# A change to a kernel

A Trainium2 kernel in raw Bass. Each change is traced through the code before it is run; then its result is given, and at the end why.

## The inputs

From the reference program:

~~~python
D_MODEL = 1024
BATCH = 1
SEQ = 256
DEPTH = 2
D_NSA = 512
D_LRU = 512
D_CONV = 512
D_MIX = D_NSA + D_LRU + D_CONV
HEAD_DIM = 64
N_HEADS = D_NSA // HEAD_DIM
N_KV = 2
N_REP = N_HEADS // N_KV
KV_W = N_KV * HEAD_DIM
L_CMP = 32
S_CMP = 16
CMP_HIDDEN = 256
L_SLC = 64
K_SEL = 16
WINDOW = 512
Q_BLOCK = 128
N_BRANCH = 3
ROPE_THETA = 10000.0
LRU_BLOCKS = 8
LRU_BLOCK_W = D_LRU // LRU_BLOCKS
LRU_CONV = 4
LRU_C = 8.0
CONV_K = 31
EPS = 1e-6
NEG = -1e30
FORCE = 1e4
COL_SIZES = (D_NSA, KV_W, KV_W, KV_W, KV_W, KV_W, KV_W, N_HEADS * N_BRANCH,
             D_NSA, D_LRU, D_LRU, D_CONV, D_CONV, D_CONV)
N_IN = D_NSA * 2 + KV_W * 6 + N_HEADS * N_BRANCH + D_LRU * 2 + D_CONV * 3
DEPTH_2 = 1
GRID_W = 64
CTX_LEN = 256
N_MOD = 6
MLA_HEADS = 4
MLA_Q_RANK = 256
MLA_KV_RANK = 128
MLA_NOPE = 128
MLA_ROPE = 64
MLA_V = 128
MLA_QK = MLA_NOPE + MLA_ROPE
ROPE_AXIS = MLA_ROPE // 2
ROPE_BASE = 10000.0
ML_HEADS = 4
ML_QK = 64
ML_V = 128
ML_CHUNK = 64
CONV_W = 3
PEER_HEADS = 8
def setup_inputs(seed=0):
    out = dict(first_inputs(seed))
    for name, value in second_inputs(seed + 1).items():
        if name != "x":
            out[name + "_2"] = value
    return out
def setup_inputs(seed=0):
    import zlib
    import numpy as np
    out = dict(_drawn_inputs(seed))
    spreads = {}
    factors = {'norm_g': 3.872,
     'b_gate': 8.0,
     'cmp_pos': 8.0,
     'lru_b_a': 8.0,
     'lru_b_i': 8.0,
     'conv_dw_b': 3.957,
     'conv_ln_g': 6.725,
     'conv_ln_b': 7.409,
     'final_g': 2.676,
     'b_ada_2': 5.685,
     'g_norm1_2': 8.0,
     'g_cq_2': 8.0,
     'g_ckv_2': 8.0,
     'g_qn_2': 8.0,
     'g_kn_2': 8.0,
     'b_igate_2': 64.0,
     'g_mlstm_2': 64.0,
     'g_norm2_2': 29.051}
    for name, (base, spread) in spreads.items():
        noise = np.random.default_rng([zlib.crc32(name.encode()), seed]).standard_normal(out[name].shape)
        drawn = base * np.exp(spread * noise) if base else spread * noise
        out[name] = __import__('jax').numpy.asarray(drawn.astype(out[name].dtype))
    for name, factor in factors.items():
        out[name] = (out[name] * factor).astype(out[name].dtype)
    return out
~~~

## The kernel

This version passes the check below. Parts that the changes do not touch are left out, as marked.

~~~python
from contextlib import ExitStack
import numpy as np
import concourse.bass as bass
from concourse import mybir
F32 = mybir.dt.float32
I32 = mybir.dt.int32
U32 = mybir.dt.uint32
ALU = mybir.AluOpType
ACT = mybir.ActivationFunctionType
AX = mybir.AxisListType
MUL, ADD, SUB, MAX, MIN = ALU.mult, ALU.add, ALU.subtract, ALU.max, ALU.min
P = 128
T = 256
NT = T // P
D = 1024
KT = D // P
# ... lines 17 to 32 left out
ML_H, ML_QK, ML_V = 4, 64, 128
# ... lines 34 to 39 left out
SIDE = 32
PEER_H, N_KEYS, TOPK = 8, 128, 16
SLOTS = PEER_H * TOPK
# ... lines 43 to 45 left out
def constants():
# ... lines 47 to 56 left out
    parts["cmp_one"] = ok.astype(float).reshape(P, -1)
    parts["blocks"] = (np.arange(P)[:, None] // CMP_PAD == np.arange(HEADS)[None]).astype(float)
    inv = (np.float32(10000.0) ** (-np.arange(0, HD, 2, dtype=np.float32) / np.float32(HD)))
    parts["inv_freq"] = np.broadcast_to(inv, (P, HD // 2))
    half = ROPE2 // 4
# ... lines 62 to 65 left out
    parts["fold"] = (np.arange(P)[:, None] % SIDE == np.arange(P)[None] % SIDE).astype(float)
    parts["iota"] = np.broadcast_to(np.arange(TOPK), (P, TOPK))
    at, where = 0, {}
# ... lines 69 to 72 left out
SIGNALS = {
    "x_normed_by_dve": ("rms_inverse", "xn_ready", "block_inverse", "block_normed", "scale1_ready", "m_inverse",
                        "x_mixed", "h2_normed", "x_scaled", "x_final", "h2_filled_by_dve"),
# ... lines 76 to 95 left out
class Events:
# ... lines 97 to 104 left out
    def tell(self, ins, name, *key, by=1):
        sem = self.sem(name)
        ins.then_inc(sem, by)
        if name.endswith("_emptied"):
            return sem, self.table[(name, *key)]
        count = SEMAPHORE.get(name, name)
        self.value[count] += by
        assert not key or (name, *key) not in self.table, (name, key)
        self.table[(name, *key)] = self.value[count]
        return sem, self.value[count]
    def at(self, name, *key):
        return self.sem(name), self.counted[(name, *key)] if self.counted else 1
# ... lines 117 to 119 left out
        self.newest, self.met = None, {}
    def wait_ge(self, sem, value):
        if self.met.get(sem.name, 0) < value:
            self.engine.wait_ge(sem, value)
            self.met[sem.name] = value
# ... lines 125 to 127 left out
    def mark(self, ins, tell=None):
# ... lines 129 to 135 left out
    def turn(self, out, a, ident, tell=None):
# ... lines 137 to 139 left out
class Vector(Runs):
    def tt(self, out, a, b, op, tell=None, settled=True):
        if settled:
            self.settle()
        return self.mark(self.engine.tensor_tensor(out, a, b, op), tell)
    def ts(self, out, a, s1, op0, s2=None, op1=None, tell=None, settled=True):
        if settled:
            self.settle()
        if s2 is None:
            return self.mark(self.engine.tensor_scalar(out, a, s1, None, op0), tell)
        return self.mark(self.engine.tensor_scalar(out, a, s1, s2, op0, op1), tell)
    def stt(self, out, a, s, b, op0, op1, tell=None, settled=True):
        if settled:
            self.settle()
        return self.mark(self.engine.scalar_tensor_tensor(out, a, s, b, op0, op1), tell)
    def copy(self, out, a, tell=None, settled=True):
        if settled:
            self.settle()
        return self.mark(self.engine.tensor_copy(out, a), tell)
    def inverse(self, out, a, tell=None):
        self.settle()
        return self.mark(self.engine.reciprocal(out, a), tell)
    def total(self, out, a, op, tell=None):
        self.settle()
        return self.mark(self.engine.tensor_reduce(out, a, AX.X, op), tell)
    def fill(self, out, value, tell=None):
        return self.mark(self.engine.memset(out, value), tell)
    def scan(self, out, a, b, init, op0, op1, tell=None, settled=True):
        if settled:
            self.settle()
        return self.mark(self.engine.tensor_tensor_scan(out, a, b, init, op0, op1), tell)
    def with_total(self, out, a, b, scale, init, op0, op1, total, tell=None):
        self.settle()
        return self.mark(self.engine.tensor_tensor_reduce(out, a, b, scale, init, op0, op1, total), tell)
class Scalar(Runs):
    def f(self, out, a, func, tell=None, settled=True, **kw):
        if settled:
            self.settle()
        return self.mark(self.engine.activation(out, a, func, **kw), tell)
    def copy(self, out, a, tell=None):
# ... lines 180 to 182 left out
    def tt(self, out, a, b, op, tell=None):
        self.settle()
        return self.mark(self.engine.tensor_tensor(out, a, b, op), tell)
    def copy(self, out, a, tell=None):
# ... lines 187 to 191 left out
class Banks:
    def __init__(self, events, pe, tiles):
        self.events, self.pe, self.tiles = events, pe, tiles
        self.turns, self.newest = [0] * len(tiles), -1
# ... lines 196 to 198 left out
    def take(self, *key):
# ... lines 200 to 204 left out
        self.events.table[("bank of", *key)] = bank
        self.events.table[(f"bank{bank}_emptied", *key)] = self.turns[bank]
        return self.tiles[bank]
    def leave(self, bank):
        self.pe.wait_ge(self.events.sem(f"bank{bank}_emptied"), self.turns[bank])
    def where(self, key):
        return self.events.table[("bank of", *key)]
    def tile(self, *key):
        return self.tiles[self.where(key)]
    def filled(self, *key):
        return (f"bank{self.where(key)}_filled", *key)
    def emptied(self, *key):
        return (f"bank{self.where(key)}_emptied", *key)
class Core:
    def __init__(self, nc, counted):
        self.nc = nc
        ev = self.events = Events(nc, counted)
        self.at = ev.at
# ... lines 223 to 226 left out
        self.sp = Sync(ev, nc.sync, "sp_done")
        tiles = [nc.alloc_psum_tensor(f"bank{i}", [P, 512], F32)[:] for i in range(8)]
        self.banks = Banks(ev, self.pe, tiles)
        self.held = tiles[4:]
    def full(self, *key):
        return self.at(*self.banks.filled(*key))
    def taken(self, *key):
        return self.at(*self.banks.emptied(*key))
# ... lines 235 to 246 left out
def first_memory(nc, stack, cond):
# ... lines 248 to 250 left out
    for name, shape in (
            ("hT", [P, KT, T]), ("xn", [P, NT, D]), ("fa", [P, FT, T]), ("fb", [P, FT, T]), ("fc", [P, FT, T]),
# ... lines 253 to 278 left out
LAYER_WEIGHTS = (
# ... lines 280 to 284 left out
    ("out2", (1, 0), ("out12", 1, 1), 4, D), ("adaA", (3, 1), ("ada", 0), KT, 512), ("out1", (2, 3), ("out12", 1, 1), 4, D),
    ("adaB", (3, 1), ("ada", 1), KT, 512), ("out0", (0, 2), ("out0", 1, 1), 4, D), ("adaC", (3, 1), ("ada", 2), KT, 512),
# ... lines 287 to 291 left out
def weight(m, l, name):
# ... lines 293 to 295 left out
    return view, (f"weights{buffer}_in", l, name)
# ... lines 297 to 315 left out
    for half in range(2):
# ... lines 317 to 321 left out
def kept_busy(c, K, bank, *widths):
    for width in widths:
        c.pe.mm(bank[:, 0:width], K["ident"], K["wide"][:, 0:width])
# ... lines 325 to 346 left out
    act.f(root, inverse, ACT.Sqrt, tell=("block_root", name, tt))
def block_normed(c, block, x, name, tt):
# ... lines 349 to 351 left out
    mean_inverse(dve, inverse, total, D, ("block_inverse", name, tt))
# ... lines 353 to 357 left out
        src, to = (block["ctx"], block["ctx"]) if name == "ctx" else (x, block["xn"])
# ... lines 359 to 361 left out
    for half in range(2):
# ... lines 363 to 373 left out
def block_filled(c, block, name, tt):
    dve, cond = c.dve, c.cond
    to, a = (block["hT_ctx"], 1) if name == "ctx" else (block["hT"], 0)
    for half in range(2):
        dve.wait_ge(*c.full("blockT", name, tt, half))
        for k in range(4):
            kt = 4 * half + k
            dve.ts(to[:, kt, tt * P:tt * P + P], c.banks.tile("blockT", name, tt, half)[:, k * P:k * P + P],
                   cond["scale1"][:, a, kt:kt + 1], MUL, cond["mod"][:, kt, a:a + 1], ADD, settled=False,
# ... lines 383 to 390 left out
def block_loads(c, block, A):
    c.sp.wait_ge(*c.taken("pw", DEPTH - 1, 2))
    c.sp.load(block["ctx"], A["ctx_2"].rearrange("b (t p) d -> p (b t) d", p=P), "ctx_in", 0)
    c.sp.load(block["fin_g"], A["final_g"].rearrange("(o n) -> o n", o=1).to_broadcast([P, D]), "fin_g_in", 0)
def first_tensor(c, m, block, K, l):
    pe, at, take, filled = c.pe, c.at, c.banks.take, c.banks.filled
    ident, hT, mixT, cond = K["ident"], m["hT"], m["mixT"], m["cond"]
    qT, kT, vr, S, PT, O = m["qT"], m["kT"], m["vr"], m["S"], m["PT"], c.held
    def by_feature(name, ch):
        view, landed = weight(m, l, name)
# ... lines 401 to 406 left out
    def by_token(name, tt, n=WIDE, l=l):
        view, landed = weight(m, l, name)
# ... lines 409 to 471 left out
    def compress(b):
        view, landed = weight(m, l, f"cmp{b}")
# ... lines 474 to 483 left out
        for half in range(2):
# ... lines 485 to 497 left out
        for half in range(2):
# ... lines 499 to 502 left out
        banks = [take("scores", l, u + g) for g in range(KV)]
# ... lines 504 to 509 left out
        banks = [take("c_scores", l, u, g) for g in range(KV)]
# ... lines 511 to 557 left out
    def pointwise(ch):
        view, landed = weight(m, l, "pw2")
        bank = take("pw", l, ch)
        if ch == 0:
            kept_busy(c, K, bank, 256)
# ... lines 563 to 568 left out
    def mix_out(key, parts, tt, n):
        bank = take(key, l, tt, n)
        for i in parts:
            view, landed = weight(m, l, f"out{i}")
            pe.wait_ge(*at(*landed))
            for k in range(4):
                pe.mm(bank[:, :], mixT[:, 4 * i + k, tt * P:tt * P + P], view[:, k, n * 512:n * 512 + 512],
                      start=(i, k) == (parts[0], 0), stop=(i, k) == (parts[-1], 3),
                      tell=filled(key, l, tt, n) if (i, k) == (parts[-1], 3) else None)
    def modulation(j):
        view, landed = weight(m, l, "ada" + "ABCD"[j])
# ... lines 580 to 586 left out
    def modulation_turned(j):
        bank = take("mod", l, j)
        kept_busy(c, K, bank, *((256, 256) if j == 3 else (256,)))
# ... lines 590 to 631 left out
    for step in range(STEPS):
        if step in (4, 16):
            kept_busy(c, K, O[0], 512 if step == 4 else 256)
# ... lines 635 to 640 left out
        if step == 3:
            kept_busy(c, K, O[0], 512, 256)
        if step == 4:
            kept_busy(c, K, O[0], 512, 512, 512)
# ... lines 645 to 659 left out
        if step == X_TURNED_AT:
            kept_busy(c, K, O[0], 512)
# ... lines 662 to 679 left out
def load_weights(c, m, A, l, name):
    sp = c.sp
# ... lines 682 to 689 left out
    view, landed = weight(m, l, name)
    sp.load(view.rearrange("p k n -> p (k n)"), src, *landed)
def load_condition(c, m, A):
    sp, rows = c.sp, m["cond"]["rows"]
# ... lines 694 to 698 left out
def load_rows(c, m, A, l):
    sp, rows, one = c.sp, m["rows"], slice(l, l + 1)
# ... lines 701 to 711 left out
def load_small(c, m, A, l):
    sp, at, one = c.sp, c.at, slice(l, l + 1)
# ... lines 714 to 730 left out
    sp, at = c.sp, c.at
# ... lines 732 to 776 left out
    dve.inverse(out, out, tell=tell)
def first_vector_start(c, m, K):
    dve, at = c.dve, c.at
# ... lines 780 to 782 left out
def positions_vector(c, m, K):
    dve, at = c.dve, c.at
# ... lines 785 to 789 left out
    part2 = float(np.float32(np.round((two_pi - part1) * 2**21) / 2**21))
# ... lines 791 to 793 left out
    for tt in range(NT):
# ... lines 795 to 803 left out
def x_normed(c, m, x, l, tt):
    dve, small = c.dve, m["small"]
    dve.wait_ge(*c.at("x_squares", l, tt))
    mean_inverse(dve, small[:, 2 + tt:3 + tt], small[:, tt:tt + 1], D, ("rms_inverse", l, tt))
    dve.wait_ge(*c.at("rms_ready", l, tt))
    dve.ts(m["xn"][:, tt, :], x[:, tt, :], small[:, 4 + tt:5 + tt], MUL, tell=("xn_ready", l, tt))
def h_filled(c, m, l, tt):
    dve = c.dve
    for half in range(2):
        dve.wait_ge(*c.full("xT", l, tt, half))
        for k in range(4):
            kt = 4 * half + k
            dve.ts(m["hT"][:, kt, tt * P:tt * P + P], c.banks.tile("xT", l, tt, half)[:, k * P:k * P + P],
                   m["gT"][:, kt:kt + 1], MUL, tell=c.banks.emptied("xT", l, tt, half) if k == 3 else None,
                   settled=False)
# ... lines 819 to 822 left out
def first_vector(c, m, block, K, x, l):
    dve, at, emptied = c.dve, c.at, c.banks.emptied
# ... lines 825 to 828 left out
    def taps(out, src, row_w, row_b, first, end, tell=None):
        dve.settle()
        step = {}
        for j in range(first, end):
            for ch in range(FT):
# ... lines 834 to 836 left out
                if j == 0:
                    step[ch] = dve.ts(out[:, ch, :], src[:, ch, 0:T], vec[:, ch, row_w:row_w + 1], MUL,
                                      vec[:, ch, row_b:row_b + 1], ADD, tell=to, settled=False)
                else:
                    step[ch] = dve.stt(out[:, ch, :], src[:, ch, j:j + T], vec[:, ch, row_w + j:row_w + j + 1],
                                       out[:, ch, :], MUL, ADD, tell=to, settled=False)
    def conv_taps(first, end):
        taps(conv, ubuf, ROW_DW, ROW_DWB, first, end, tell=("conv_done", l) if end == DW_TAPS else None)
    def taps_after(*key):
        if key in TAPS_AFTER:
            conv_taps(*TAPS_AFTER[key])
    cos, sin, r1, r2, qr, kr, vr = (m[n] for n in ("cos", "sin", "r1", "r2", "qr", "kr", "vr"))
    def rotate(tt, out, src, g, i, bank_tell=None, tell=None):
# ... lines 850 to 860 left out
        dve.tt(v2, a, s4, MUL, tell=bank_tell)
# ... lines 862 to 864 left out
    def queries(tt, l=l):
# ... lines 866 to 868 left out
    def compressed_rotated(tt, l=l):
# ... lines 870 to 913 left out
        dve.ts(sT, sT, 0.5, MUL, tell=("sT_ready", 0))
# ... lines 915 to 920 left out
    for tt in range(NT):
# ... lines 922 to 943 left out
    taps(xc, lbuf, ROW_LC, ROW_LCB, 0, LRU_TAPS, tell=("xc_ready", l))
# ... lines 945 to 955 left out
    def compressed_scores(u, qt):
        of = slice(qt * CMP_PAD, qt * CMP_PAD + CMP_PAD)
# ... lines 958 to 964 left out
        dve.tt(pc, pc, wide(mc.unsqueeze(2), [P, HEADS, CMP_PAD]), SUB, tell=("c_shifted", l, u))
# ... lines 966 to 1014 left out
    def lru_scan():
        dve.settle()
        for ch in range(FT):
            dve.scan(fc[:, ch, :], fa[:, ch, :], fd[:, ch, :], 0.0, MUL, ADD,
                     tell=("lru_scanned", l) if ch == FT - 1 else None, settled=ch == 0)
# ... lines 1020 to 1032 left out
        dve.tt(conv, conv, wide(mean.unsqueeze(1), [P, FT, T]), SUB, tell=("conv_centred", l))
# ... lines 1034 to 1036 left out
        dve.inverse(inv, inv, tell=("conv_inverse", l))
    def layer_norm_end():
# ... lines 1039 to 1041 left out
        for ch in range(FT):
            dve.ts(conv[:, ch, :], conv[:, ch, :], vec[:, ch, ROW_LNG:ROW_LNG + 1], MUL,
                   vec[:, ch, ROW_LNB:ROW_LNB + 1], ADD, tell=("conv_normed", l) if ch == FT - 1 else None, settled=False)
    def conv_act():
        dve.wait_ge(*at("conv_tanh", l))
        dve.stt(act, act, 1.0, conv, ADD, MUL, tell=("conv_act_ready", l))
# ... lines 1048 to 1051 left out
    def add_out(key, tt, n):
        dve.wait_ge(*full(key, l, tt, n))
        part = x[:, tt, n * 512:n * 512 + 512]
        dve.tt(part, tile(key, l, tt, n)[:, :], part, ADD, tell=emptied(key, l, tt, n), settled=False)
# ... lines 1056 to 1103 left out
    for step in range(STEPS):
# ... lines 1105 to 1121 left out
        if l + 1 == DEPTH:
            for work in BLOCK_NORMS.get(step, ()):
                block_normed(c, block, x, *work)
# ... lines 1125 to 1137 left out
def first_scalar(c, m, block, x, l):
    act, at, emptied = c.act, c.at, c.banks.emptied
# ... lines 1140 to 1143 left out
    half, neg = (m["sc"][:, i * 2 * FT:(i + 1) * 2 * FT].rearrange("p (c l) -> p c l", l=DEPTH)[:, :, l] for i in range(2))
    def squares(l, tt):
        if l:
            act.wait_ge(*c.taken("out0", l - 1, tt, 1))
        else:
            act.wait_ge(*at(f"x{tt}_in", 0))
# ... lines 1150 to 1212 left out
        act.f(fd, fd, ACT.Sqrt, tell=("lru_root", l))
# ... lines 1214 to 1254 left out
    for step in range(STEPS):
# ... lines 1256 to 1272 left out
        if l + 1 == DEPTH:
            for work in BLOCK_NORMS.get(step, ()):
                block_squares(c, block, x, *work)
# ... lines 1276 to 1278 left out
MIX_WEIGHTS = {
# ... lines 1280 to 1282 left out
    "out0": ("wo", 0, 4, D), "out1": ("w0", 0, 4, D), "out1 again": ("wo", 0, 4, D)}
# ... lines 1284 to 1287 left out
SOURCES = [[(0, 1, 2), (0, 1, 2, 3)], [(0, 1, 2, 3), (0, 1, 3)]]
ROWS2 = SIDE + ML_H
def mix_weight(m, name):
    buffer, col, k, n = MIX_WEIGHTS[name]
    view = m[buffer][:, col:col + k * n].rearrange("p (k n) -> p k n", k=k)
    return view, ("mix_ukv_in" if name == "ukv" else f"mix_{buffer}_in", name)
def second_memory(nc, stack):
    def tile(name, shape, dt=F32):
        return stack.enter_context(nc.sbuf_tensor("e_" + name, shape, dt))[:]
    m = {}
    for name, shape, dt in (
            ("h2q", [P, 2, D], F32), ("hT", [P, 2 * KT * T], F32), ("gt2", [P, D], F32), ("w_pq", [P, KT, 2 * P], F32),
# ... lines 1300 to 1306 stand in the diff
    m["rest"], m["hot"] = m["hot"][:, 0:TOPK * TOPK], m["hot"].rearrange("p (a i j) -> p a i j", a=2, i=TOPK)
    return m
def mix_memory(nc, stack, second, cond):
    def tile(name, shape, dt=F32):
        return stack.enter_context(nc.sbuf_tensor("m_" + name, shape, dt))[:]
    m = dict(cond, gt2=second["gt2"])
    first, later = {}, {}
    for name, shape in (("ctx", [P, NT, D]), ("xn", [P, NT, D]), ("w0", [P, 4096]), ("w1", [P, 4096])):
        m[name] = tile(name, shape)
    for name, shape in (("W", [P, 2, 2, TILES, P]), ("mixT", [P, KT, P]), ("o_gate", [P, ML_H * ML_V]),
                        ("qnT", [P, MLA_H, P])):
        first[name] = tile(name + "0", shape)
    for name, shape in (
            ("knT", [P, MLA_H, 2 * T]), ("krT", [P, 2, 2 * T]), ("qrT", [P, 2, T]), ("qnT", [P, MLA_H, P]),
# ... lines 1321 to 1325 left out
    for name, shape in (
            ("wo", [P, 4096]), ("gt1", [P, D]), ("v_ext", [P, TILES, ML_H, ML_V + 1]), ("qk_lat", [P, 4, T + 2]),
# ... lines 1328 to 1334 left out
    m["fin_g"], m["sq"] = second["h2q"][:, 0], second["h2q"][:, 1]
# ... lines 1336 to 1358 left out
    first["xn"], first["sq"] = first["W"].rearrange("p b d s t -> p (b d s t)")[:, 0:D], m["sq"]
# ... lines 1360 to 1362 left out
    later["xn"], later["sq"] = later["W"].rearrange("p b d s t -> p (b d s t)")[:, 0:D], lat[:, 0:D]
# ... lines 1364 to 1368 left out
def mix_tensor(c, m, K):
    pe, at, take, filled = c.pe, c.at, c.banks.take, c.banks.filled
# ... lines 1371 to 1392 left out
    def conv_input(o):
# ... lines 1394 to 1396 left out
        col = (o if o < 4 else o - 2) * P
        for k in range(KT):
            pe.mm(bank[:, 0:T], view[:, k, col:col + P], hTs[o < 4][:, k, :],
# ... lines 1400 to 1430 left out
        for half in range(2):
# ... lines 1432 to 1438 left out
        for half in range(2):
# ... lines 1440 to 1474 left out
    for n in range(last - 1):
        heads_turned(n)
        product(n + 2)
        for work in HEAD_FILL.get(n, ()):
            fill(*work)
# ... lines 1480 to 1484 left out
    kept_busy(c, K, tile.values, 256)
# ... lines 1486 to 1488 left out
    for h in range(MLA_H):
# ... lines 1490 to 1498 left out
        for work in TILE_FILL.get(h, ()):
            fill(*work)
# ... lines 1501 to 1504 left out
        for work in TILE_LATE.get(h, ()):
            fill(*work)
# ... lines 1507 to 1527 left out
class TileOnTensor:
    def __init__(self, c, m, K, tt):
        self.c, self.m, self.K, self.tt, self.s = c, m, K, tt, m["tile"][tt]
        self.values, self.out = c.banks.tiles[(4, 6)[tt]], c.banks.tiles[6:8]
    def att_scores(self, *heads):
        c, m, tt = self.c, self.m, self.tt
        banks = [c.banks.take("att_scores", tt, h) for h in heads]
        for bank, h in zip(banks, heads):
            c.pe.mm(bank[:, :], self.s["qnT"][:, h, :], m["knT"][:, h, :], start=True, stop=False)
        for bank, h in zip(banks, heads):
            side = slice((h % 2) * ROPE2, (h % 2) * ROPE2 + ROPE2)
# ... lines 1539 to 1541 left out
        c, tt, p_sb = self.c, self.tt, self.s["p_sb"]
# ... lines 1543 to 1548 left out
        c, tt, PT = self.c, self.tt, self.s["PT"]
# ... lines 1550 to 1556 left out
        c, tt = self.c, self.tt
# ... lines 1558 to 1563 left out
        c, tt = self.c, self.tt
# ... lines 1565 to 1569 left out
    def lstm_scores(self, h):
        c, m, tt = self.c, self.m, self.tt
        half = slice((h % 2) * ML_QK, (h % 2) * ML_QK + ML_QK)
# ... lines 1573 to 1577 left out
        c, tt, W = self.c, self.tt, self.s["W"]
# ... lines 1579 to 1587 left out
        c, tt = self.c, self.tt
# ... lines 1589 to 1594 left out
        c, m, tt = self.c, self.m, self.tt
# ... lines 1596 to 1609 left out
        c, tt = self.c, self.tt
        for half in range(2):
# ... lines 1612 to 1617 left out
    sp = c.sp
# ... lines 1619 to 1621 left out
def mix_sync(c, m, K, A):
    sp, at = c.sp, c.at
# ... lines 1624 to 1628 left out
    sp.load(m["gt1"], A["b_ada_2"][:, 2 * D:3 * D].to_broadcast([P, D]), "m_small_in", "gt1")
    sp.load(m["gt2"], A["b_ada_2"][:, 5 * D:6 * D].to_broadcast([P, D]), "m_small_in", "gt2")
# ... lines 1631 to 1639 left out
def mix_vector(c, m, K, x):
    dve, at, emptied = c.dve, c.at, c.banks.emptied
# ... lines 1642 to 1649 left out
    def ranks(o):
# ... lines 1651 to 1653 left out
        dve.copy(ckv[:, o, :], tile("mla", o)[:, Q_RANK:B_QK], settled=False)
        dve.tt(gates[:, o, :], tile("mla", o)[:, B_QK:B_QK + 16], m["b_if"], ADD, tell=emptied("mla", o), settled=False)
# ... lines 1656 to 1658 left out
        to = raw[:, ch % 2, :]
# ... lines 1660 to 1664 left out
        to = T if ch < 4 else 0
# ... lines 1666 to 1687 left out
    def gate_rows(a):
        dve.wait_ge(*full("gate", a))
        dst = m["gt1"] if a < 6 else m["gt2"]
        cols = slice(a % 2 * 512, a % 2 * 512 + 512)
        dve.tt(dst[:, cols], tile("gate", a)[:, :], dst[:, cols], ADD, tell=emptied("gate", a))
# ... lines 1693 to 1714 left out
    for d in range(2):
        of = slice(d * SIDE, d * SIDE + ML_H)
# ... lines 1717 to 1738 left out
    def sums(d):
        side = slice(d * SIDE, d * SIDE + ML_H)
# ... lines 1741 to 1754 left out
    dve.tt(E, F, M, ADD, tell=("E_sum", 0))
# ... lines 1756 to 1782 left out
        dve.tt(b, b, r1, ADD, tell=("heads_normed", n))
# ... lines 1784 to 1788 left out
    def columns():
        dve.wait_ge(*full("lstm_cols"))
        bank = tile("lstm_cols")[:, 0:(TILES + NT) * ROWS2].rearrange("p (i r) -> p i r", r=ROWS2)
        for d in range(2):
            cols = bank[:, :, d * SIDE:d * SIDE + ML_H]
            dve.copy(m["gcol"][:, d], cols[:, 0:TILES, :])
            dve.copy(m["ecol"][:, :, :, d], cols[:, TILES:, :], tell=emptied("lstm_cols") if d else None)
# ... lines 1796 to 1838 left out
class TileOnVector:
    def __init__(self, c, m, K, x, tt):
        self.c, self.m, self.K, self.x, self.tt, self.s = c, m, K, x, tt, m["tile"][tt]
        self.values, self.out = c.banks.tiles[(4, 6)[tt]], c.banks.tiles[6:8]
    def att_max(self, h):
        c, tt = self.c, self.tt
# ... lines 1845 to 1851 left out
        c, tt = self.c, self.tt
# ... lines 1853 to 1859 left out
        c, tt, to = self.c, self.tt, self.s["masked"]
# ... lines 1861 to 1865 left out
    def scored(self, h):
        c, tt, W = self.c, self.tt, self.s["W"]
# ... lines 1868 to 1873 left out
        for d, a, z in runs:
            c.dve.tt(W[:, d, a:z, :], W[:, d, a:z, :], bank[:, a:z, :], MUL, settled=(d, a) == (0, 0),
                     tell=c.banks.emptied("lstm_scores", tt, h) if (d, a, z) == runs[-1] else None)
    def lstm_summed(self, half):
        c, m, tt, dve = self.c, self.m, self.tt, self.c.dve
        hs = slice(2 * half, 2 * half + 2)
# ... lines 1880 to 1888 left out
        dve.tt(b, num[:, :, 1, 0:ML_V], wide(d[:, :, 1:2], shape), MUL, settled=False)
# ... lines 1890 to 1893 left out
    def lstm_gated(self, half):
        c, m, tt, dve = self.c, self.m, self.tt, self.c.dve
        hs = slice(2 * half, 2 * half + 2)
# ... lines 1897 to 1900 left out
    def mixed(self):
        c, tt, xn = self.c, self.tt, self.s["xn"]
        for h in range(2):
            cols = slice(h * 512, h * 512 + 512)
            c.dve.wait_ge(*c.at("mix_done", tt, 1, h))
            c.dve.tt(xn[:, cols], self.out[h][:, :], self.m["gt1"][:, cols], MUL)
            c.dve.tt(self.x[:, tt, cols], self.x[:, tt, cols], xn[:, cols], ADD, tell=("x_mixed", tt, h))
    def mean_inverse(self):
        c, tt, small = self.c, self.tt, self.m["small"]
        mean = small[:, 58 + tt:59 + tt]
        c.dve.wait_ge(*c.at("m_squares", "h2", tt, 0))
        c.dve.ts(mean, small[:, 56 + tt:57 + tt], 1.0 / D, MUL, EPS, ADD)
        c.dve.wait_ge(*c.at("m_squares", "h2", tt, 1))
        c.dve.stt(mean, small[:, 62 + tt:63 + tt], 1.0 / D, mean, MUL, ADD)
        c.dve.inverse(mean, mean, tell=("m_inverse", "h2", tt))
    def filled(self, to, half):
        c, m, tt = self.c, self.m, self.tt
        c.dve.wait_ge(*c.full("h2T", tt, half))
        for k in range(4):
            kt = 4 * half + k
            c.dve.ts(to[:, kt, tt * P:tt * P + P], c.banks.tile("h2T", tt, half)[:, k * P:k * P + P], m["scale2"][:, kt:kt + 1], MUL,
                     m["mod"][:, 24 + kt, 0:1], ADD,
                     tell=c.banks.emptied("h2T", tt, half) if k == 3 else ("h2_filled_by_dve", tt, kt), settled=False)
    def normed(self):
        c, tt = self.c, self.tt
        c.dve.wait_ge(*c.at("m_root", "h2", tt))
        c.dve.ts(self.s["xn"], self.x[:, tt, :], self.m["small"][:, 60 + tt:61 + tt], MUL, tell=("h2_normed", tt))
def mix_scalar(c, m, K, x):
    act, at, emptied = c.act, c.at, c.banks.emptied
# ... lines 1930 to 1941 left out
        act.f(inv, root, ACT.Sqrt, tell=("m_root", name))
# ... lines 1943 to 1954 left out
    def product(n):
# ... lines 1956 to 1959 left out
        for half in range(2):
            to = slice(2 * half, 2 * half + 2)
# ... lines 1962 to 1981 left out
        act.f(inv, root, ACT.Sqrt, tell=("head_root", n))
# ... lines 1983 to 2039 left out
class TileOnScalar:
    def __init__(self, c, m, K, x, tt):
        self.c, self.m, self.K, self.x, self.tt, self.s = c, m, K, x, tt, m["tile"][tt]
    def att_exp(self, h):
        c, m, tt, p_sb = self.c, self.m, self.tt, self.s["p_sb"]
# ... lines 2045 to 2051 left out
        c, tt, PT = self.c, self.tt, self.s["PT"]
# ... lines 2053 to 2057 left out
        c, tt = self.c, self.tt
# ... lines 2059 to 2061 left out
    def decays(self, h):
        c, m, tt, W = self.c, self.m, self.tt, self.s["W"]
# ... lines 2064 to 2068 left out
        work = sorted(((d, src) for d in range(2) for src in SOURCES[tt][d]), key=lambda w: w[1] != NT + tt)
        for d, src in work:
# ... lines 2071 to 2073 left out
            else:
                c.act.f(to, c.banks.tile("levels", tt, h)[:, d * P:d * P + P], ACT.Exp, bias=bias, scale=-1.0,
                        tell=c.banks.emptied("levels", tt, h) if (d, src) == work[-1] else None)
    def outputs(self, h):
        c, tt = self.c, self.tt
# ... lines 2079 to 2082 left out
        c, tt, small = self.c, self.tt, self.m["small"]
# ... lines 2084 to 2086 left out
        c, tt = self.c, self.tt
# ... lines 2088 to 2092 left out
    def squares(self):
        c, tt = self.c, self.tt
        for h, total in enumerate((56 + tt, 62 + tt)):
            cols = slice(h * 512, h * 512 + 512)
            c.act.wait_ge(*c.at("x_mixed", tt, h))
            c.act.f(self.s["sq"][:, cols], self.x[:, tt, cols], ACT.Square, accum_out=self.m["small"][:, total:total + 1],
                    settled=h == 0, tell=("m_squares", "h2", tt, h))
    def root(self):
        c, tt, small = self.c, self.tt, self.m["small"]
        c.act.wait_ge(*c.at("m_inverse", "h2", tt))
        c.act.f(small[:, 60 + tt:61 + tt], small[:, 58 + tt:59 + tt], ACT.Sqrt, tell=("m_root", "h2", tt))
    def filled(self, to, half):
        c, m, tt = self.c, self.m, self.tt
        c.act.wait_ge(*c.full("h2T", tt, half))
        for k in range(4):
            kt = 4 * half + k
            c.act.f(to[:, kt, tt * P:tt * P + P], c.banks.tile("h2T", tt, half)[:, k * P:k * P + P], ACT.Identity,
                    scale=m["scale2"][:, kt:kt + 1], bias=m["mod"][:, 24 + kt, 0:1], settled=k == 0,
                    tell=c.banks.emptied("h2T", tt, half) if k == 3 else ("h2_filled_by_act", tt, kt))
BUFS, BATCH = TOPK, 4
QUARTERS = P // SIDE
LEAD = 5
TURNS = [(h, 0) for h in range(LEAD)] + [(LEAD - 1, 1)] + [(h, t) for h in range(LEAD, PEER_H) for t in range(NT)]
TURNS += [(h, 1) for h in range(LEAD - 1)]
PER_TURN = BUFS // BATCH
BATCHES = len(TURNS) * PER_TURN
ROOM_AT = {2: 8, 3: 17}
def places_of_batches():
    place, before, latest = [], [], {0: None, 1: None}
    for g in range(BATCHES):
        latest.update({p: None for p, first in ROOM_AT.items() if first == g})
        p = min(latest, key=lambda p: (-1 if latest[p] is None else latest[p], p))
# ... lines 2125 to 2128 left out
PLACE, BEFORE = places_of_batches()
LAST_OF = {tile: max(k for k, t in enumerate(TURNS) if t[1] == tile) for tile in range(NT)}
FIRST_OF = {tile: min(k for k, t in enumerate(TURNS) if t[1] == tile) for tile in range(NT)}
def parts_of_batch(g):
    size = 2 if g < ROOM_AT[3] else BATCH
    return [(c, c + size) for c in range(0, BATCH, size)]
def last_part(g):
    return g, parts_of_batch(g)[-1][0]
ROUTING_STEPS = ("queries", "copied", "scores", "scored", "halves", "candidates", "places", "list", "weights", "weighted")
# ... lines 2138 to 2141 left out
def routing_at(half):
    return [(step, k) for k, halves in ROUTING_AT.items() for step, at_half in zip(ROUTING_STEPS, halves) if at_half == half]
def second_tile_at(g):
    work = [("values", g - 1)] if 1 <= g <= MLA_H else []
    work += [("attention", g)] if g < MLA_H else []
    work += [("outputs", g - 4)] if 4 <= g < 4 + ML_H else []
    work += [("levels", g - 3)] if 3 <= g < 3 + ML_H else []
    return work + {5: [("att_out",)], 6: [("att_turn",)], 7: [("out0", 0)], 8: [("out0", 1), ("summed", 0)],
# ... lines 2150 to 2152 left out
def peer_memory(nc, stack, second, cond):
# ... lines 2154 to 2156 left out
    m["uv"] = [tile(f"uv{j}", [P, 2 * D]) for j in range(BUFS)]
    more = tile("h2q1", [P, QUARTERS, D])
    left = second["hT"][:, KT * T:].rearrange("p (c d) -> p c d", c=2)
    m["h2q"] = [[left[:, 0], left[:, 1], second["h2q"][:, 0], second["h2q"][:, 1]], [more[:, c] for c in range(QUARTERS)]]
    m["hT"] = second["hT"][:, 0:KT * T].rearrange("p (k t) -> p k t", k=KT)
    m["scores"] = cond["mod_rows"][:, 0:2 * N_KEYS].rearrange("p (a k) -> p a k", a=2)
    m["fold_w"] = cond["mod_rows"][:, 2 * N_KEYS:].rearrange("p (b n s) -> p b n s", b=2, n=BATCH)
    return m
def peer_tensor(c, m, mix, K):
    pe, at, take, filled = c.pe, c.at, c.banks.take, c.banks.filled
    bank_k, bank_q = c.banks.tiles[0:2]
    acc = [c.banks.tiles[4:6], c.banks.tiles[6:8]]
    hT, ident = m["hT"], K["ident"]
    h2_rows = [m["h2q"][tt][QUARTERS - 1] for tt in range(NT)]
# ... lines 2171 to 2175 left out
        tt = TURNS[k][1]
# ... lines 2177 to 2191 left out
    def scores(k):
        held = keys_held(k)
        pe.wait_ge(*at(f"{held}_in", key_turn(k)))
# ... lines 2195 to 2197 left out
    def spread(bank, src, tell):
# ... lines 2199 to 2204 left out
    def list_spread(k):
        pe.wait_ge(*at("chosen_set", k))
        leave_keys()
        spread(bank_k[:, 2 * P + BUFS:2 * P + 2 * BUFS], m["e01"][:, 0], ("list_spread", k))
        in_keys[:] = [("list_set", k)]
    def weights_spread(k):
        pe.wait_ge(*at("routed", k))
        leave_keys()
        spread(bank_k[:, 2 * P:2 * P + BUFS], m["best"][:, k % 2], ("weight_spread", k))
        in_keys[:] = [("weight_set", k)]
    def tokens_turned(tt):
        for half in range(2):
# ... lines 2217 to 2220 left out
    def quarter_spread(tt, q):
        tokens = slice(q * SIDE, q * SIDE + SIDE)
        for half in range(2):
            bank = take("h2q", tt, q, half)
            if q == 0:
                pe.wait_ge(*c.taken("h2_rows", tt, half))
            pe.mm(bank[:, :], K["spread"][tokens, :], h2_rows[tt][tokens, half * 512:half * 512 + 512],
                  tell=filled("h2q", tt, q, half))
    def add(g, c0, c1):
        k, batch = divmod(g, PER_TURN)
        tt = TURNS[k][1]
        first, last = (k, batch) == (FIRST_OF[tt], 0), (k, batch) == (LAST_OF[tt], PER_TURN - 1)
        if first:
            for bank in ((4, 5), (6, 7))[tt]:
# ... lines 2235 to 2246 stand in the diff
            pe.mm(acc[tt][h][n * SIDE:n * SIDE + SIDE, :], m["diag"][:, j, :], m["uv"][j][:, D + h * 512:D + h * 512 + 512],
                  start=first, stop=last, skip_group_check=True, tile_position=(0, n * SIDE), tell=tell)
    def route(steps, *names):
        for step, k in steps:
            if step not in names:
                continue
            if step == "queries":
                queries(k)
            elif step == "scores":
                scores(k)
            elif step == "list":
# ... lines 2258 to 2292 left out
    kept_busy(c, K, bank_q, 256)
# ... lines 2294 to 2297 left out
    kept_busy(c, K, bank_k, 512)
    quarter_spread(0, 0)
    kept_busy(c, K, bank_k, 512)
# ... lines 2301 to 2304 left out
    scores(1)
    c.banks.rotate(7)
    later.att_scores(0)
    output_gate(mix, c, range(KT // 2, KT))
    c.banks.rotate(2, 3, 7)
    quarter_spread(0, 2)
    quarter_spread(0, 3)
    for g in range(BATCHES):
        route(routing_at(2 * g), "list")
        for step in second_tile_at(g):
            mixers(*step)
        one, *others = parts_of_batch(g)
# ... lines 2317 to 2322 stand in the diff
        route(routing_at(2 * g), "scores", "weights", "queries")
        for more in others:
            add(g, *more)
        route(routing_at(2 * g + 1), "scores", "weights", "queries")
def key_turn(k):
    return k - 1 if k and TURNS[k][0] == TURNS[k - 1][0] else k
LOADED = [k for k in range(len(TURNS)) if key_turn(k) == k]
def keys_held(k):
    return ("keys", "keysT")[LOADED.index(key_turn(k)) % 2]
def load_head(c, m, A, k):
    sp, at = c.sp, c.at
    head, n = TURNS[k][0], LOADED.index(k)
    if n >= 2:
        sp.wait_ge(*at("scores_done", LOADED[n - 1] - 1))
    sp.load(m[keys_held(k)].rearrange("p a n -> p (a n)"), A["keys"][head], f"{keys_held(k)}_in", k)
    if k:
        sp.wait_ge(*at("queries_done", k - 1))
    sp.load(m["w_pq"].rearrange("p k n -> p (k n)"), A["w_pq"][head], "w_pq_in", k)
def peer_sync(c, m, mix, A, x, out):
    sp, at = c.sp, c.at
    sp.wait_ge(*c.full("rope", len(HEAD_WORK) - 1))
    for k in range(len(TURNS)):
        if k == 5:
            sp.wait_ge(*at("mix_done", 1, 0, 1))
            mix_load(c, mix, A, "out1 again")
        if key_turn(k) == k:
            load_head(c, m, A, k)
# ... lines 2350 to 2356 stand in the diff
    dve, at = c.dve, c.at
    h2q, bank_k = m["h2q"], c.banks.tiles[0]
    acc = [c.banks.tiles[4:6], c.banks.tiles[6:8]]
    sv, si, sif, cand, hot, best, pos, part, partf, e01, gap, norm, rest = (
        m[n] for n in ("sv", "si", "sif", "cand", "hot", "best", "pos", "part", "partf", "e01", "gap", "norm", "rest"))
    def top16(values, scratch, out_v, out_i):
        dve.settle()
        dve.mark(c.nc.vector.max(out_v[:, 0:8], values))
        dve.settle()
        dve.mark(c.nc.vector.max_index(out_i[:, 0:8], out_v[:, 0:8], values))
        dve.settle()
        dve.mark(c.nc.vector.match_replace(scratch, out_v[:, 0:8], values, -3e38))
# ... lines 2369 to 2372 left out
    shape = [P, TOPK, TOPK]
    def halves(k):
        dve.wait_ge(*at("scores_set", k))
        for a in range(2):
            top16(m["scores"][:, a, :], rest[:, 0:N_KEYS], sv[:, a, :], si[:, a, :])
        dve.settle()
        dve.copy(sif, si, tell=("halves_done", k))
    def candidates(k):
# ... lines 2381 to 2383 left out
        dve.tt(cand.rearrange("p (i j) -> p i j", i=TOPK), wide(sv[:, 0, :].unsqueeze(2), shape),
               wide(sv[:, 1, :].unsqueeze(1), shape), ADD)
        top16(cand, rest, top, pos)
        dve.tt(gap, top, wide(top[:, 0:1], [P, TOPK]), SUB, tell=("gap_set", k))
    def places(k):
        top, total = best[:, k % 2], norm[:, k % 2:k % 2 + 1]
        both = [P, 2, TOPK, TOPK]
        dve.ts(part[:, 0], pos, 4, ALU.logical_shift_right)
        dve.ts(part[:, 1], pos, 15, ALU.bitwise_and, settled=False)
        dve.copy(partf, part)
        dve.tt(hot, wide(partf.unsqueeze(3), both), wide(K["iota"].unsqueeze(1).unsqueeze(1), both), ALU.is_equal)
        dve.tt(hot, hot, wide(sif.unsqueeze(2), both), MUL)
        dve.total(e01, hot, ADD)
        dve.stt(e01[:, 0], e01[:, 0], float(N_KEYS), e01[:, 1], MUL, ADD, tell=("chosen_set", k))
        dve.wait_ge(*at("exp_set", k))
        dve.inverse(total, total)
        dve.ts(top, top, total, MUL, tell=("routed", k))
    def listed(k):
# ... lines 2402 to 2409 stand in the diff
            if step not in names:
                continue
            if step == "halves":
                halves(k)
            elif step == "candidates":
                candidates(k)
            elif step == "places":
                places(k)
            elif step == "list":
                listed(k)
    def dots(g, c0, c1):
        tt = TURNS[g // PER_TURN][1]
        for n in range(c0, c1):
            j = PLACE[g] * BATCH + n
            dve.wait_ge(*at(f"uv_in{j}", g))
            if n == c0 and BEFORE[g] is not None:
                dve.wait_ge(*at("gelu_set", *last_part(BEFORE[g])))
            if g // PER_TURN == FIRST_OF[tt]:
                dve.wait_ge(*c.taken("h2q", tt, n, 1))
            u = m["uv"][j][:, 0:D]
            dve.mark(c.nc.vector.tensor_tensor_reduce(u, u, h2q[tt][n], 1.0, 0.0, MUL, ADD, m["dot"][:, j:j + 1]),
                     ("dots_set", g, c0) if n == c1 - 1 else None)
    def finish(tt):
        g = LAST_OF[tt] * PER_TURN + PER_TURN - 1
        for h in range(2):
# ... lines 2435 to 2442 stand in the diff
            later.att_max(*a)
        elif step == "att_out":
            later.attention_out()
        elif step == "summed":
            later.lstm_summed(*a)
        elif step == "gated":
            later.lstm_gated(*a)
        elif step == "normed":
            later.mean_inverse()
    def mixers_after(step, *a):
        if step == "levels":
# ... lines 2454 to 2463 left out
    halves(0)
    candidates(0)
    places(0)
    listed(0)
    halves(1)
    later.att_max(0)
    for g in range(BATCHES):
# ... lines 2471 to 2475 left out
        if not others:
            route(routing_at(2 * g), "halves", "candidates", "places")
        for step in second_tile_at(g):
            mixers_after(*step)
        if others:
            route(routing_at(2 * g), "halves", "candidates", "places")
# ... lines 2482 to 2485 left out
        route(routing_at(2 * g + 1), "halves", "candidates", "places")
# ... lines 2487 to 2489 left out
def peer_scalar(c, m, mix, K, x):
    act, at = c.act, c.at
    bank_k, bank_q = c.banks.tiles[0:2]
# ... lines 2493 to 2502 left out
    def soft(k):
        act.wait_ge(*at("gap_set", k))
        act.f(m["best"][:, k % 2], m["gap"], ACT.Exp, accum_out=m["norm"][:, k % 2:k % 2 + 1], tell=("exp_set", k))
    def weighted(k):
        act.wait_ge(*at("weight_spread", k))
        act.copy(m["weight"][:, k % 2], bank_k[:, 2 * P:2 * P + BUFS], tell=("weight_set", k))
    def gelu(g, c0, c1):
        cols = slice(PLACE[g] * BATCH + c0, PLACE[g] * BATCH + c1)
        act.wait_ge(*at("dots_set", g, c0))
        act.f(m["act"][:, cols], m["dot"][:, cols], ACT.Gelu, tell=("gelu_set", g, c0))
        if BEFORE[g] is not None:
            for half in range(c0 // 2, (c1 + 1) // 2):
                act.wait_ge(*at(f"uv_free{PLACE[g]}{half}", BEFORE[g]))
        for n in range(c0, c1):
            j = PLACE[g] * BATCH + n
            act.f(m["diag"][:, j, :], m["fold_w"][:, g % 2, n, :], ACT.Copy, scale=m["act"][:, j:j + 1], settled=n == c0,
                  tell=("diags_set", g, c0) if n == c1 - 1 else None)
    def folded(g):
        k, batch = divmod(g, PER_TURN)
        for n in range(BATCH):
            slot = batch * BATCH + n
            act.f(m["fold_w"][:, g % 2, n, :], K["fold"], ACT.Copy, scale=m["weight"][:, k % 2, slot:slot + 1], settled=n == 0)
    def tokens_set(tt):
        for half in range(2):
            act.wait_ge(*c.full("h2_rows", tt, half))
            act.copy(m["h2q"][tt][QUARTERS - 1][:, half * 512:half * 512 + 512], c.banks.tile("h2_rows", tt, half),
                     tell=c.banks.emptied("h2_rows", tt, half))
    def quarter_set(tt, q):
        for half in range(2):
            act.wait_ge(*c.full("h2q", tt, q, half))
            act.copy(m["h2q"][tt][q][:, half * 512:half * 512 + 512], c.banks.tile("h2q", tt, q, half),
                     tell=c.banks.emptied("h2q", tt, q, half))
# ... lines 2535 to 2592 left out
    for g in range(BATCHES):
# ... lines 2594 to 2596 left out
        for step in sorted(second_tile_at(g), key=lambda step: step[0] != "levels"):
            mixers(*step)
        route(routing_at(2 * g), "scored", "candidates", "weighted")
        if second_tile_at(g) or any(step == "candidates" for step, _ in routing_at(2 * g)):
            act.f(m["spare"], m["spare"], ACT.Gelu)
        for more in others:
            gelu(g, *more)
        for step in second_tile_at(g):
            mixers_late(*step)
        route(routing_at(2 * g + 1), "copied", "scored", "candidates", "weighted")
        if g + 1 < BATCHES:
            folded(g + 1)
# ... lines 2609 to 2614 stand in the diff
    for g in range(BATCHES):
        if g % PER_TURN == 0:
            pool.wait_ge(*at("list_set", g // PER_TURN))
        for n in range(BATCH):
            if BEFORE[g] is None and PLACE[g] == 1 and n == 0:
                pool.wait_ge(*c.full("o", 1))
            if BEFORE[g] is None and PLACE[g] == 2 and n == 0:
                pool.wait_ge(*at("att_values", 1, MLA_H - 1))
            if BEFORE[g] is None and PLACE[g] == 2 and n == BATCH - 1:
                pool.wait_ge(*c.full("lstm_scores", 1, ML_H - 1))
            if BEFORE[g] is None and PLACE[g] == 3 and n == 0:
                pool.wait_ge(*c.taken("h2T", 1, 1))
            if BEFORE[g] is not None:
                pool.wait_ge(*at(f"uv_free{PLACE[g]}{n // 2}", BEFORE[g]))
            j, slot = PLACE[g] * BATCH + n, g % PER_TURN * BATCH + n
            if g < BATCHES - 1:
# ... lines 2631 to 2642 stand in the diff
def parts_of(nc, keep, A, out, counted):
    c = Core(nc, counted)
    _, where = constants()
    x = nc.alloc_sbuf_tensor("x_sb", [P, NT, D], F32)[:]
    table = nc.alloc_sbuf_tensor("constants", [P, max(b for _, b in where.values())], F32)[:]
    K = {name: table[:, a:b] for name, (a, b) in where.items()}
    zeros = where["zeros"][0]
    K["spread"], K["fold"] = K["fold"], K["fold"][:, 0:SIDE]
    K["ones"] = K["cmp_one"][:, CMP_PAD:CMP_PAD + 1]
    K["masks"] = table[:, zeros + P:zeros + 3 * P].rearrange("p (d t) -> p d t", d=2)
    K["wide"] = table[:, 0:4 * P]
# ... lines 2654 to 2700 left out
def declared(nc, arrays):
    A = {}
    for name, a in arrays.items():
        A[name] = nc.dram_tensor(f"in_{name}_dram", a.shape, mybir.dt.from_np(a.dtype), kind="ExternalInput").ap()
    return A, nc.dram_tensor("out_0_dram", (T, D), F32, kind="ExternalOutput").ap()
# ... lines 2706 to 2729 left out
def kernel(**inputs):
# ... lines 2731 to 2735 left out
    laid = [("constants", constants()[0]), ("experts", rows), *weights_laid(inputs), ("w_pq", w_pq), ("keys", keys)]
# ... lines 2737 to 2742 left out
    return r.results[0]["out_0_dram"].reshape(1, T, D)
~~~

## The check

Each version is built for the chip and then run in the instruction-level simulator with its race detector on. The run must end, and the outputs must be finite and agree with the reference within bounds. A version can fail by a data race, a semaphore race, a deadlock, NaN or inf, wrong values, a read of memory that it has not written, or a refusal by the build. The simulator fills memory that was never written with NaN and refuses most reads of bytes that still belong to an earlier tile.

## Change 1, to the kernel above

~~~diff
--- before.py
+++ after.py
@@ -1300,7 +1300,7 @@
             ("keys", [P, 2, P], F32), ("keysT", [P, 2, P], F32), ("qT", [P, 2, P], F32), ("cand", [P, TOPK * TOPK], F32),
             ("hot", [P, 2 * TOPK * TOPK], F32), ("diag", [P, BUFS, SIDE], F32),
             ("dot", [P, BUFS], F32), ("act", [P, BUFS], F32), ("spare", [P, 1], F32),
-            ("listed", [P, 2, BUFS], U32), ("listed_uv", [P, 2, BATCH], U32), ("weight", [P, 2, BUFS], F32), ("sv", [P, 2, TOPK], F32), ("si", [P, 2, TOPK], U32),
+            ("listed", [P, 2, BUFS], U32), ("listed_uv", [P, 3, BATCH], U32), ("weight", [P, 2, BUFS], F32), ("sv", [P, 2, TOPK], F32), ("si", [P, 2, TOPK], U32),
             ("sif", [P, 2, TOPK], F32), ("best", [P, 2, TOPK], F32), ("pos", [P, TOPK], U32), ("part", [P, 2, TOPK], U32),
             ("partf", [P, 2, TOPK], F32), ("e01", [P, 2, TOPK], F32), ("gap", [P, TOPK], F32), ("norm", [P, 8], F32)):
         m[name] = tile(name, shape, dt)
@@ -2235,12 +2235,10 @@
                 c.banks.leave(bank)
         pe.wait_ge(*at("diags_set", g, c0))
         work = [(h, n) for h in range(2) for n in range(c0, c1)]
-        if g == BATCHES - 1:
-            work.sort(key=lambda w: w[1])
         for h, n in work:
             j = PLACE[g] * BATCH + n
             if g == BATCHES - 1:
-                pe.wait_ge(*at(f"v_in{j}", g))
+                pe.wait_ge(*at(f"v_in{j}", g, h))
             tell = (f"uv_free{PLACE[g]}{n // 2}", g) if h and n % 2 else None
             if last and (h, n) == (0, BATCH - 1):
                 tell = ("sum_done", tt)
@@ -2317,6 +2315,8 @@
         if g == BATCHES - 2:
             c.banks.leave(2)
             kept_busy(c, K, c.banks.tiles[2], *[512] * 5)
+        if g == BATCHES - 1:
+            kept_busy(c, K, c.banks.tiles[2], *[512] * 3)
         add(g, *one)
         for step in second_tile_at(g):
             mixers_after(*step)
@@ -2350,7 +2350,7 @@
     for tt in range(NT):
         for h in range(2):
             cols = slice(h * 512, h * 512 + 512)
-            sp.wait_ge(*at("x_final_by_pool" if (tt, h) == (NT - 1, 0) else "x_final", tt, h))
+            sp.wait_ge(*at("x_final", tt, h))
             sp.load(out[tt * P:tt * P + P, cols], x[:, tt, cols], "stored", tt, h)
     sp.wait_ge(*at("stored", NT - 1, 1))
 def peer_vector(c, m, mix, K, x):
@@ -2402,8 +2402,9 @@
         dve.wait_ge(*at("list_spread", k))
         spread = bank_k[:, 2 * P + BUFS:2 * P + 2 * BUFS]
         if k == len(TURNS) - 1:
-            for half in range(2):
-                dve.ts(m["listed_uv"][:, half], spread[:, BUFS - BATCH:BUFS], 2.0, MUL, float(half), ADD)
+            dve.ts(m["listed_uv"][:, 0], spread[:, BUFS - BATCH:BUFS], 2.0, MUL)
+            for h in range(2):
+                dve.ts(m["listed_uv"][:, 1 + h], spread[:, BUFS - BATCH:BUFS], 4.0, MUL, 2.0 + h, ADD, settled=False)
         dve.copy(m["listed"][:, k % 2], spread, tell=("list_set", k))
     def route(steps, *names):
         for step, k in steps:
@@ -2435,8 +2436,7 @@
             cols = slice(h * 512, h * 512 + 512)
             dve.wait_ge(*(at(f"uv_free{PLACE[g]}1", g) if h else at("sum_done", tt)))
             dve.tt(h2q[tt][0][:, cols], acc[tt][h], m["gt2"][:, cols], MUL, tell=("x_scaled", tt, h))
-            if (tt, h) != (NT - 1, 0):
-                dve.tt(x[:, tt, cols], x[:, tt, cols], h2q[tt][0][:, cols], ADD, tell=("x_final", tt, h))
+            dve.tt(x[:, tt, cols], x[:, tt, cols], h2q[tt][0][:, cols], ADD, tell=("x_final", tt, h))
     first, later = TileOnVector(c, mix, K, x, 0), TileOnVector(c, mix, K, x, 1)
     def mixers(step, *a):
         if step == "attention" and a[0]:
@@ -2609,6 +2609,7 @@
 def peer_gpsimd(c, m, A, x):
     pool, at = c.pool, c.at
     halves = A["experts"].rearrange("n (a d) -> (n a) d", a=2)
+    quarters = A["experts"].rearrange("n (a d) -> (n a) d", a=4)
     def fetch(to, rows, of, *tell):
         ins = c.nc.gpsimd.indirect_dma_start(out=to, out_offset=None, in_=rows, in_offset=bass.IndirectOffsetOnAxis(ap=of, axis=0))
         c.events.tell(ins, *tell, by=16)
@@ -2631,12 +2632,10 @@
                 fetch(m["uv"][j], A["experts"], m["listed"][:, g // PER_TURN % 2, slot:slot + 1], f"uv_in{j}", g)
             else:
                 fetch(m["uv"][j][:, 0:D], halves, m["listed_uv"][:, 0, n:n + 1], f"uv_in{j}", g)
-    for n in range(BATCH):
-        j = PLACE[BATCHES - 1] * BATCH + n
-        fetch(m["uv"][j][:, D:2 * D], halves, m["listed_uv"][:, 1, n:n + 1], f"v_in{j}", BATCHES - 1)
-    cols = slice(0, 512)
-    pool.wait_ge(*at("x_scaled", NT - 1, 0))
-    pool.tt(x[:, NT - 1, cols], x[:, NT - 1, cols], m["h2q"][NT - 1][0][:, cols], ADD, tell=("x_final_by_pool", NT - 1, 0))
+    for h in range(2):
+        for n in range(BATCH):
+            j, col = PLACE[BATCHES - 1] * BATCH + n, D + h * 512
+            fetch(m["uv"][j][:, col:col + 512], quarters, m["listed_uv"][:, 1 + h, n:n + 1], f"v_in{j}", BATCHES - 1, h)
 def program(nc, A, out, counted):
     with ExitStack() as keep:
         return parts_of(nc, keep, A, out, counted)
~~~

### Trace

1. The diff, hunk by hunk.
 - `listed_uv` grows from [P, 2, BATCH] to [P, 3, BATCH] U32, which is 16 more bytes per partition.
 - In `add`, the sort for the last batch goes. The wait becomes `at(f"v_in{j}", g, h)`.
 - At g == BATCHES - 1, the tensor queue gets three 512-wide `kept_busy` matmuls into bank 2.
 - `peer_sync` waits on `x_final` for every (tt, h).
 - `listed` writes rows 0, 1 and 2 of `listed_uv`, the last two with `settled=False`.
 - `finish` makes the final add on the vector engine in all four cases.
 - `peer_gpsimd` gains the view `quarters`.
 - Four v fetches of 1024 columns become eight of 512. Each pair tells one semaphore `v_in{j}`. The pool add is removed.

2. Indices. TURNS holds 5 + 1 + 6 + 4 = 16 turns, PER_TURN = 16 / 4 = 4 and BATCHES = 64, so the last batch is g = 63. An `experts` row is u then v, 2048 floats. `halves` row 2i is u. `quarters` rows are 512 floats wide, and 4i+2 and 4i+3 are the two halves of v. The new `dve.ts` computes 4·i + 2 + h, so h = 0 gives 4i+2 and h = 1 gives 4i+3. With 128·128 experts the largest index is 65535, below 2^24 and exact in fp32. The destination columns `D + h * 512` match what `add` reads for h. Values and shapes are right.

3. Who writes `listed_uv` before the pool reads it? The first `ts` settles by default. The two unsettled ones read PSUM columns nobody is writing, and each writes its own row. The closing `dve.copy(..., tell=("list_set", k))` settles before it runs, and the pool waits on `list_set` at g = 60. All three rows are then complete. `ts` with no s2 takes the form already used in `x_normed`. The operand checks hold as well: fp32 PSUM read by the vector engine, U32 written to SBUF.

4. Could the v fetches overwrite a buffer still in use? At g = 63 the loop waits `uv_free{PLACE}{n // 2}` at `BEFORE[g]` for n = 0..3 before each u fetch. The eight v fetches come later on the same pool sequencer, so the old contents have been consumed. Columns D..D+511 and D+512..2047 are disjoint from each other and from the u half that `dots` overwrites. No memory conflict appears among the writers.

5. Bank 2. At g = 62 the code runs `c.banks.leave(2)` and then five matmuls into that bank. At g = 63 three more follow. Could another engine have started reading bank 2 in between? The printed `second_tile_at` terms end at g = 7, and the later dictionary entries are partly left out. The shown routing steps use `bank_k` and `bank_q`, tiles 0 and 1. No printed line reads bank 2 between the two places, so nothing is found here.

6. Tensor order at g = 63. `parts_of_batch(63)` is [(0, 4)], since 63 is not below 17. `work` is now (0,0) (0,1) (0,2) (0,3) (1,0) (1,1) (1,2) (1,3). `sum_done` rides on (0,3), `uv_free..0` on (1,1) and `uv_free..1` on (1,3). `finish` waits `sum_done` for h = 0 and `uv_free..1` for h = 1. Each accumulator half is complete by then: h = 0 uses `acc[tt][0]` and h = 1 the next bank.

7. `x_final`. `finish` now tells ("x_final", 1, 0), and the sync queue waits on exactly that key. The add settles after the multiply. `x_final` belongs to the shared group `x_normed_by_dve`, which the vector engine alone raises in queue order. The removed pool add takes its wait on `x_scaled` with it, and nothing else printed needs `x_final_by_pool`. This closes.

8. `v_in{j}`. The fetch loop is `for h in range(2): for n in range(BATCH):` with `fetch(..., f"v_in{j}", BATCHES - 1, h)`, and `fetch` tells by 16. For one j the table becomes (g, 0) → 16 and (g, 1) → 32, because the semaphore's name lacks h. The keys are distinct, so the assert in `tell` passes.

9. Is the h = 1 fetch held until the h = 0 fetch of the same j has landed or been waited for? Pool order is h0 n0, n1, n2, n3, then h1 n0, n1, n2, n3. There is no `wait_ge` in this loop. Three other fetches stand between the two of one j, which is only issue distance. Both DMAs can therefore be in flight on `v_in{j}` at once.

10. What does the tensor engine's wait mean then? For (h = 0, n = 0) it is `v_in{j} >= 16`. The Trainium skill's DMA page says a DMA's increments come one per SDMA engine as each finishes. It adds that two DMAs in flight sharing a semaphore can meet the lower count with a mixture of both. Say engine 0 has finished both transfers while engine 15 has finished neither: the count can reach 16 with parts of the first transfer missing. The matmul would then read columns D..D+511 before they are written.

11. Could queue order save it? The same page states that DMAs through one engine are not ordered in completion of their writes, and that nothing orders DMAs across the 16 engines. The second wait, at 32, is sound since it needs every increment. The first, at 16, is not.

12. Do other printed semaphores share increments in this way? `uv_in{j}` is raised again only after `uv_free`, which follows use of the earlier data. `keys_in` and `w_pq_in` reloads wait `scores_done` and `queries_done`. `stored` takes four overlapping increments, but its printed wait is for the last key, the full total. In the old code each `v_in{j}` had exactly one DMA. The 16 for h = 0, with a second unordered 16 behind it, is new.

13. Weighing. Indices, list rows, buffer reuse, the vector final add and bank 2 all hold on the printed lines. The fault left is that for each of four j, a wait for 16 can be met by either of two unordered increments. It is structural and independent of timing, so a race detector should name it as a semaphore race. The early read of `uv` would be its consequence. The remaining doubt is whether the detector treats fetches of one pool queue as ordered. The forecast is a semaphore race on `v_in{j}`.

Verdict before the run: it fails with a semaphore race (chance of passing: 17 in 100).

### Result

The version failed with a semaphore race.

~~~text
SemaphoreRace: PE (I-7005) waits for semaphore $171 v_in0 >= 16, which can be met by Pool (I-11121) (incremented it to 16) and also by Pool (I-11133) (incremented it to 32): on hardware the wait may pass after either.
~~~

## Trying a fix

Steps 8 to 10 found it: I-11121 is the h = 0 fetch raising `v_in0` to 16, and I-11133 the h = 1 fetch raising it to 32, beside PE's wait I-7005 for 16. Each half needs its own semaphore, which keeps the fetches overlapping.

~~~diff
--- before.py
+++ after.py
@@ -2239,5 +2239,5 @@
             j = PLACE[g] * BATCH + n
             if g == BATCHES - 1:
-                pe.wait_ge(*at(f"v_in{j}", g, h))
+                pe.wait_ge(*at(f"v{h}_in{j}", g))
             tell = (f"uv_free{PLACE[g]}{n // 2}", g) if h and n % 2 else None
             if last and (h, n) == (0, BATCH - 1):
@@ -2636,5 +2636,5 @@
         for n in range(BATCH):
             j, col = PLACE[BATCHES - 1] * BATCH + n, D + h * 512
-            fetch(m["uv"][j][:, col:col + 512], quarters, m["listed_uv"][:, 1 + h, n:n + 1], f"v_in{j}", BATCHES - 1, h)
+            fetch(m["uv"][j][:, col:col + 512], quarters, m["listed_uv"][:, 1 + h, n:n + 1], f"v{h}_in{j}", BATCHES - 1)
 def program(nc, A, out, counted):
     with ExitStack() as keep:
~~~

Eight fetches now raise eight semaphores once each, so every wait for 16 has a single possible source and covers just the columns its matmul reads. The new risk is four more semaphores, against one no longer used for `x_final_by_pool`; with the failing one numbered 171 of 256, room is likely. Creation on demand by name in the left-out part of `Events` is likely too. A fault in the left-out uses of bank 2 could still have been hidden. Chance of passing: 88 in 100.

The patched version passed the check.

The run confirms that the split semaphores cure the fault in the simulator; the patched version was not run on a chip. No wait was added, so the eight fetches still overlap, and only more semaphores are used. The forecast's saving of one semaphore from `x_final_by_pool` is a guess at the left-out `SEMAPHORE` mapping. The pass leaves open whether the added bank 2 matmuls or the moved final add are needed, since no run tested either alone.

## Why change 1 failed

The deciding rule is in the Trainium skill's DMA page: two DMAs in flight on one semaphore can fill a count before the first has landed, and DMAs on one queue are not ordered in completion. Before the change, one v fetch per semaphore protected these lines.

By that page a chip could be harmed too: the matmul could read columns D to D+511 of `uv` before all of them were written (not run).

The trace in hindsight. Steps 8 to 11 decided it, and they hold.

Step 5 rests partly on left-out entries of `second_tile_at`. Step 13's doubt, whether the detector treats one pool queue's fetches as ordered, is settled for the two increments of `v_in0`: it does not order them. The patched version keeps the bank 2 matmuls, the `quarters` indexing, the `listed_uv` rows and the vector engine's final add, so the closings of steps 2 to 7 fit its pass in the simulator.

To carry over. When several DMAs can be in flight at once, such as the pieces of one that was split, check whether they share a semaphore and whether any wait asks for less than their full total. Such a partial wait does not show that the first one has landed. A later DMA may share the semaphore when it is ordered after that wait, or after the increments that the wait counts.
